# A change to a kernel

A Trainium2 kernel in raw Bass. Each change is traced through the code before it is run; then its result is given, and at the end why.

## The inputs

From the reference program:

~~~python
D_MODEL = 1024
BATCH = 1
SEQ = 512
DEPTH = 1
HEAD_DIM = 64
NORM_EPS = 1e-6
RWKV_HEADS = 8
RWKV_WIDTH = RWKV_HEADS * HEAD_DIM
LORA_DECAY = 64
LORA_AAA = 64
LORA_GATE = 128
RWKV_COLS = 3 * RWKV_WIDTH + LORA_DECAY + LORA_AAA + LORA_GATE
RWKV_SPLITS = (RWKV_WIDTH, 2 * RWKV_WIDTH, 3 * RWKV_WIDTH,
               3 * RWKV_WIDTH + LORA_DECAY, 3 * RWKV_WIDTH + LORA_DECAY + LORA_AAA)
RWKV_GN_EPS = 64e-5
CONV_WIDTH = 512
CONV_K = 3
CONV_COLS = 3 * CONV_WIDTH
ATTN_GROUPS = ((128, 1), (512, 4), (2048, 16))
HEADS_PER_GROUP = 4
ATTN_HEADS = HEADS_PER_GROUP * len(ATTN_GROUPS)
ATTN_WIDTH = ATTN_HEADS * HEAD_DIM
ATTN_COLS = 3 * ATTN_WIDTH
ATTN_OUT_WIDTH = HEADS_PER_GROUP * HEAD_DIM
ALIBI_MAX_EXP = 8.0
N_BRANCH = 3
GATE_COLS = N_BRANCH * D_MODEL
IN_COLS = RWKV_COLS + CONV_COLS + ATTN_COLS + GATE_COLS
IN_SPLITS = (RWKV_COLS, RWKV_COLS + CONV_COLS, RWKV_COLS + CONV_COLS + ATTN_COLS)
D_FF = ((8 * D_MODEL + 767) // 768) * 256
~~~

The reference program's inputs, by name, type and shape:

~~~text
x: float32 [1, 512, 1024]
norm_mix_pre: float32 [1, 1024]
norm_mix_post: float32 [1, 1024]
norm_ffn_pre: float32 [1, 1024]
norm_ffn_post: float32 [1, 1024]
w_in: float32 [1, 1024, 8704]
rwkv_mu: float32 [1, 1792]
rwkv_w0: float32 [1, 512]
rwkv_w_up: float32 [1, 64, 512]
rwkv_a0: float32 [1, 512]
rwkv_a_up: float32 [1, 64, 512]
rwkv_g_up: float32 [1, 128, 512]
rwkv_k_k: float32 [1, 512]
rwkv_k_a: float32 [1, 512]
rwkv_r_k: float32 [1, 8, 64]
rwkv_ln_w: float32 [1, 512]
rwkv_ln_b: float32 [1, 512]
conv_w: float32 [1, 3, 512]
w_branch: float32 [1, 1280, 1024]
w_out: float32 [1, 1024, 1024]
w_ffn_in: float32 [1, 1024, 5632]
w_ffn_out: float32 [1, 2816, 1024]
~~~

## The kernel

This version passes the check below. Parts that the changes do not touch are left out, as marked.

~~~python
import math
from contextlib import ExitStack
import concourse.bass as bass
from concourse import mybir
def hybrid_layer(nc, x, norm_mix_post, norm_ffn_pre, norm_ffn_post, w_in, rwkv_w_up, rwkv_a_up, rwkv_g_up,
                 rwkv_ln_w, rwkv_ln_b, w_branch, w_out, w_ffn_in, w_ffn_out, x_t, channel_params, out, spill):
    F = mybir.dt.float32
    R = mybir.dt.float32r
    I32 = mybir.dt.int32
    ALU = mybir.AluOpType
    ACT = mybir.ActivationFunctionType
    AX = mybir.AxisListType.X
    P = 128
    SEQ, D = x.shape[1], x.shape[2]
    NT = SEQ // P
    KT = D // P
    HD = 64
    RW = rwkv_ln_w.shape[1]
    NH = RW // HD
    NJ = RW // P
    CW = 512
    CJ = CW // P
    HG, NG, NK = 4, 3, 2
# ... lines 24 to 29 left out
    RT = 3 * NJ + 2
    GATE0 = w_in.shape[2] - 3 * D
    PROJ_T = GATE0 // P
    CONV_T = 0
    ATT_T = RT + 3 * CJ
    SPILL_CONV, SPILL_ATT, SPILL_GATE = 0, 3 * CJ, PROJ_T - RT
# ... lines 36 to 40 left out
    PITCH = SEQ + PAD
    LEVELS = 6
    SC = 256
    SLOT = KT * SC
    N_RWKV = RT * P // SC
# ... lines 46 to 54 left out
    S_FIN = S_OUT + N_OUT
# ... lines 56 to 60 left out
    C_W0 = C_MU + RT
    C_A0 = C_W0 + NJ
    C_KK = C_A0 + NJ
    C_KA = C_KK + NJ
# ... lines 65 to 75 left out
    with ExitStack() as ctx:
        top = [(nc.sbuf_base + 127) // 128 * 128]
        def size(shape):
            return (4 * math.prod(shape[1:]) + 31) // 32 * 32
        def fixed(name, shape, dt=F):
            t = nc.alloc_sbuf_tensor_at(name, shape, dt, offset=top[0])
            top[0] += size(shape)
            return t
        w_raw = fixed("w_raw", [P, 2, SLOT])
        w_hi = fixed("w_hi", [P, 2, SLOT], R)
        w_lo = fixed("w_lo", [P, 2, SLOT], R)
        AT_A = top[0]
        a_hi = fixed("a_hi", [P, KT, SEQ], R)
        a_lo = fixed("a_lo", [P, KT, SEQ], R)
        ident = fixed("ident", [P, P])
        causal_chunk = fixed("causal_chunk", [P, 4, HD])
        AT_RUN = top[0]
        chunk_run = fixed("chunk_run", [P, SEQ])
# ... lines 94 to 102 stand in the diff
        small = fixed("small", [P, 128])
        RESIDUE = (nc.sbuf_base + 127) // 128 * 128 % 512
        ARENA = top[0] + (RESIDUE - top[0]) % 512
        def arena(name, shape, offset, dt=F):
            assert ARENA + offset + size(shape) <= nc.sbuf_usable_end, (name, offset)
            return nc.alloc_sbuf_tensor_at(name, shape, dt, offset=ARENA + offset), offset + size(shape)
# ... lines 109 to 111 left out
        AT_S = up32(RT * PITCH * 4)
        AT_C = up32((RT + CJ) * PITCH * 4)
        AT_Q = up32(ATT_T * PITCH * 4)
        y_c, AT_TAIL = arena("y_c", [P, 2, SEQ], AT_YC)
        causal, _ = arena("causal", [P, 2, P], AT_Q)
        wide_mask, _ = arena("wide_mask", [P, LEVELS, HD], AT_Q + 4 * 2 * P)
# ... lines 118 to 122 left out
        b_hi, o = arena("b_hi", [P, KT, SEQ], (AT_Q + 4 * 5 * P + 511) // 512 * 512, R)
        b_lo, o = arena("b_lo", [P, KT, SEQ], o, R)
# ... lines 125 to 127 left out
        bias_win, _ = arena("bias_win", [P, HG, 2 * P], AT_YC)
        bias_dil, AT_ROWS = arena("bias_dil", [P, HG, 2 * P], AT_TAIL)
# ... lines 130 to 137 left out
        skip_f, _ = arena("skip_f", [P, P], AT_ROWS + 4 * 2 * NJ * P)
        weights, _ = arena("weights", [P, NK, SEQ], AT_TAIL)
# ... lines 140 to 144 left out
        yb_hi, o = arena("yb_hi", [P, CJ, SEQ], (up32((CONV_T + CJ) * PITCH4) + 511) // 512 * 512, R)
        yb_lo, _ = arena("yb_lo", [P, CJ, PITCH], CONV_T * PITCH4, R)
        pt_buf, o = arena("pt_buf", [P, 2, 2 * SEQ], o)
        ya_hi_last, o = arena("ya_hi_last", [P, 1, SEQ], o, R)
# ... lines 149 to 151 left out
        ya_hi_pair = nc.alloc_sbuf_tensor_at("ya_hi_pair", [P, 2, SEQ], R, offset=AT_LORA)
        ya_hi_next = nc.alloc_sbuf_tensor_at("ya_hi_next", [P, 1, SEQ], R, offset=AT_RUN)
# ... lines 154 to 158 left out
        xm, o = arena("xm", [P, RT, P], AT_Q)
        sig, e = arena("sig", [P, 2, NJ, P], o)
        wt, _ = arena("wt", [P, NH, HD], o)
        cum, o = arena("cum", [P, NJ, P], e)
        tt, _ = arena("tt", [P, NH, HD], e)
        prev, o = arena("prev", [P, NJ, P], o)
        ep, o = arena("ep", [P, NJ, P], o)
        kk, e = arena("kk", [P, NJ, P], o)
# ... lines 167 to 183 stand in the diff
        yc_lo, o = arena("yc_lo", [P, 2, SEQ], o, R)
        assert o <= ATT_T * PITCH4
        g_att, o = arena("g_att", [P, KT, SEQ], up32((ATT_T + 2) * PITCH4))
        tmp, o = arena("tmp", [P, 2, SEQ], o)
        merged, o = arena("merged", [P, KT, SEQ], o)
        g_ab, o = arena("g_ab", [P, 2, 2, 2, SEQ], max(o, AT_TAIL))
        assert o <= (AT_TAIL + 4 * (5 * NH * HD + NJ * P + 2 * RW) + 512 + 511) // 512 * 512
# ... lines 191 to 196 left out
        BLK, HALF = KT // 2 * P, SEQ // 2
# ... lines 198 to 200 left out
        for i in range(N_FORMS):
            t, o = arena(f"form_hi_{i}", [P, KT // 2, HALF], o, R)
            form_hi.append(t)
            t, o = arena(f"form_lo_{i}", [P, KT // 2, HALF], o, R)
            form_lo.append(t)
        AT_FORM = lambda i: 4 * FT * SEQ + i * 4 * KT * HALF
        x1, _ = arena("x1", [P, NT, D], o)
        squares, row_at = arena("squares", [P, D], AT_FORM(S3))
        row, _ = arena("row", [P, D], row_at)
        gain_ffn, _ = arena("gain_ffn", [P, D], AT_FORM(A22))
        f_hi, f_lo = [], []
        for i in range(2):
            t, o = arena(f"f_hi_{i}", [P, 2, SEQ], AT_FORM(i), R)
            f_hi.append(t)
            t, o = arena(f"f_lo_{i}", [P, 2, SEQ], o, R)
            f_lo.append(t)
        a_norm, _ = arena("a_norm", [P, KT, SEQ], 4 * SEQ * 6)
        s_raw, _ = arena("s_raw", [P, 4, KT // 2, HALF], 4 * SEQ * 14)
        f_gate = nc.alloc_sbuf_tensor_at("f_gate", [P, SEQ], F, offset=AT_RUN)
        f_silu = nc.alloc_sbuf_tensor_at("f_silu", [P, SEQ], F, offset=AT_RUN + 4 * SEQ)
        def turned_over(name, shape, offset, dt=F):
            assert offset + size(shape) <= 2 * 4 * KT * SEQ
            return nc.alloc_sbuf_tensor_at(name, shape, dt, offset=AT_A + offset), offset + size(shape)
        late_hi, o = turned_over("late_hi", [P, 2, 3 * BLK], 0, R)
        late_lo, o = turned_over("late_lo", [P, 2, 3 * BLK], o, R)
# ... lines 226 to 230 left out
        first_late_hi, _ = arena("first_late_hi", [P, 3 * BLK], 4 * SEQ * 8, R)
        first_late_lo, _ = arena("first_late_lo", [P, 3 * BLK], 4 * SEQ * 11, R)
        t12_raw = nc.alloc_sbuf_tensor_at("t12_raw", [P, 2 * BLK], F, offset=AT_RUN)
        t4_first, _ = arena("t4_first", [P, 2, BLK], 4 * SEQ * 18)
        t12_first, _ = arena("t12_first", [P, 2 * BLK], 4 * SEQ * 14)
        t12_second, _ = arena("t12_second", [P, 2 * BLK], 4 * SEQ * 16)
        x1_wide, o = arena("x1_wide", [P, NT, D], 0)
        z_gained, o = arena("z_gained", [P, 2, D], o)
        ps = ctx.enter_context(nc.psum_tensor("ps", [P, 8, SEQ], F))
        class Signal:
            def __init__(self, name, per=1):
                self.sem, self.per = ctx.enter_context(nc.semaphore(name)), per
            def at(self, turn=0, k=0):
                return turn * self.per + k + 1
        def sem(name):
            return ctx.enter_context(nc.semaphore(name))
        raw_loaded = [sem("raw_loaded_even"), sem("raw_loaded_odd")]
        hi_ready, lo_ready, slot_used = sem("hi_ready"), sem("lo_ready"), sem("slot_used")
# ... lines 249 to 255 stand in the diff
        root_x_ready, rstd_x_ready, a_ready = sem("root_x_ready"), sem("rstd_x_ready"), sem("a_ready")
        ln_loaded, spilled = sem("ln_loaded"), [sem("spilled_even"), sem("spilled_odd")]
        win_loaded, dil_loaded, conv_loaded = sem("win_loaded"), sem("dil_loaded"), sem("conv_loaded")
        conv_step, scores_read = sem("conv_step"), sem("scores_read")
# ... lines 260 to 272 left out
        a_hi_ready, a_lo_ready = sem("a_hi_ready"), sem("a_lo_ready")
        proj_out = sem("proj_out")
        v_turned, v_ready = sem("v_turned"), sem("v_ready")
        scores_done, scores_max, probs_ready = sem("scores_done"), sem("scores_max"), sem("probs_ready")
        probs_turned, probs_t_ready, pv_done = sem("probs_turned"), sem("probs_t_ready"), sem("pv_done")
# ... lines 278 to 287 stand in the diff
        mt_done, mt_ready = Signal("mt_done", NH // 2), Signal("mt_ready", NH // 2)
        pairs_ready, halves_ready = Signal("pairs_ready"), Signal("halves_ready")
        excess_done, excess_turned = Signal("excess_done", LEVELS - 1), Signal("excess_turned", LEVELS - 2)
        cross_done, cross_ready = Signal("cross_done"), Signal("cross_ready")
        w_done, w_ready = Signal("w_done"), Signal("w_ready")
        x_done, x_ready = Signal("x_done", 2), Signal("x_ready", 2)
        u_done, u_ready = Signal("u_done", 2), Signal("u_ready", 2)
        s_done, s_ready = Signal("s_done", 2), Signal("s_ready", 2)
        y_done = Signal("y_done", 2)
        y_mid, y_sq, y_var = Signal("y_mid"), Signal("y_sq"), Signal("y_var")
        y_std, y_ready, y_turned, y_a_ready = Signal("y_std"), Signal("y_ready"), Signal("y_turned"), Signal("y_a_ready")
# ... lines 299 to 309 left out
                self.sem, self.base = earlier, used
        def after_turns(signal):
            return Later(signal.sem, NT * signal.per)
        mix_loaded = [Later(second_loaded[i], 16) for i in range(2, 4)]
        plain_lo_landed = [[sem(f"plain_lo_landed_{b}_{half}") for half in range(2)] for b in range(2)]
# ... lines 315 to 329 stand in the diff
        late_hi_made = after_turns(ops_ready)
        late_neg_made = after_turns(g_ready)
        late_lo_first = after_turns(rk_ready)
        plain_neg = after_turns(y_a_ready)
        p1_done = after_turns(toks_done)
        q5_done = after_turns(toks_ready)
        c11_done = after_turns(bonus_done)
        u2_done = after_turns(pairs_ready)
        c12_done = after_turns(halves_ready)
        u3_done = after_turns(cross_done)
        c21_done = after_turns(cross_ready)
        p1_kept = after_turns(w_done)
        q5_kept = after_turns(w_ready)
        y_less = after_turns(y_mid)
        gate1_made = after_turns(y_std)
        f1_made = after_turns(y_turned)
        gate2_made = after_turns(u_done)
# ... lines 347 to 371 left out
        at = lambda h, c: c if h < NH // 2 else 1 - c
# ... lines 373 to 407 left out
        row_scale = g_up
# ... lines 409 to 428 left out
        row_diag = lora_up[:].rearrange("p (t c) -> p t c", t=NT)
# ... lines 430 to 435 left out
        class Chain:
            def __init__(self, eng, s):
                self.eng, self.sem, self.base, self.k, self.per, self.turn = eng, s, 0, 0, 0, 0
            def link(self, ins):
                self.k += 1
                ins.then_inc(self.sem, 1)
                self.eng.wait_ge(self.sem, self.turn * self.per + self.base + self.k)
            def loop(self, per):
                self.base, self.k, self.per = self.base + self.k, 0, per
            def begin(self, turn):
                self.turn, self.k = turn, 0
            def end(self, turns):
                assert self.k == self.per, (self.k, self.per)
                self.base, self.k, self.per, self.turn = self.base + self.per * turns, 0, 0, 0
        @block.sync
        def _(sp):
# ... lines 452 to 456 left out
            def load(n, parts):
                b = par(n)
# ... lines 459 to 462 left out
            def par(n):
                return par.b
            half8 = lambda b: w_raw[:, b].rearrange("p (k c) -> p k c", k=KT)
            half2 = lambda b: w_raw[:, b].rearrange("p (k c) -> p k c", k=2)
            xt = x_t.rearrange("(k p) t -> p k t", p=P)
            for i, (k0, k1) in enumerate(PIECES):
                sp.dma_start(x_ct[:, k0:k1], xt[:, k0:k1]).then_inc(piece_loaded[i], 16)
# ... lines 470 to 478 stand in the diff
            FIRST_LATE = S_REST - 3
            with sp.Fori(1, FIRST_LATE // 2, 1) as i:
                for b in range(2):
                    par.b = b
                    load(i * 2 + b, [(half8(b), wi2[i, b])])
            sd = spill.rearrange("t p s -> p t s")
            sp.wait_ge(xm_ready.sem, NT)
# ... lines 486 to 488 left out
            for n in range(FIRST_LATE, S_REST + 2):
                par.b = n % 2
                load(n, [(half8(par.b), wi[n])])
# ... lines 492 to 496 left out
            for n in range(S_REST + 2, N_WIN):
                par.b = n % 2
                load(n, [(half8(par.b), wi[n])])
# ... lines 500 to 502 left out
            def load_merge(g):
                par.b = S_MERGE[g] % 2
                load(S_MERGE[g], [(half8(par.b), wb[:, 0:2 * NJ, g * SC:(g + 1) * SC])])
# ... lines 506 to 510 left out
            par.b = S_ATT % 2
            load(S_ATT, [(half2(par.b), wb[:, 2 * NJ:BT, :])])
# ... lines 513 to 527 left out
            for m in range(N_OUT):
                par.b = (S_OUT + m) % 2
                load(S_OUT + m, [(half2(par.b), wo[m])])
# ... lines 531 to 539 left out
            for n in range(N_PLAIN):
                par.b = (S_FIN + n) % 2
                dst = w_raw[:, par.b].rearrange("p (k half c) -> p k half c", k=KT, half=2)
                if n == N_PLAIN - 1:
                    lo_summed(sp, n - 2)
                    for half in range(2):
                        sp.dma_start(dst[:, :, half], wf2[n, half]).then_inc(raw_loaded[par.b], 16)
                else:
                    load(S_FIN + n, [(dst[:, :, 0], wf2[n, 0]), (dst[:, :, 1], wf2[n, 1])])
            def mix_raw_free(s):
                sp.wait_ge(b_lo_made.sem, b_lo_made.base + s + 1)
                sp.wait_ge(t4_made.sem, t4_made.base + s + 1)
# ... lines 552 to 563 left out
            for m in range(N_FOUT):
                par.b = (S_FOUT + m) % 2
                if m < 2:
                    mix_raw_free(N_MIX - 2 + m)
                    sp.dma_start(half2(par.b), wd[m]).then_inc(raw_loaded[par.b], 16)
                else:
                    load(S_FOUT + m, [(half2(par.b), wd[m])])
# ... lines 571 to 589 left out
        def _(pool):
# ... lines 591 to 593 left out
            def low(n, b):
                pool.wait_ge(hi_ready, n + 1)
                for q in range(LO_PARTS):
                    c = slice(q * SLOT // LO_PARTS, (q + 1) * SLOT // LO_PARTS)
                    g.tensor_tensor(w_lo[:, b, c], w_raw[:, b, c], w_hi[:, b, c].bitcast(F), ALU.subtract).then_inc(lo_ready, 1)
            for i, (k0, k1) in enumerate(PIECES):
# ... lines 600 to 604 left out
                g.tensor_tensor(w_lo[:, 0, c], w_raw[:, 0, c], w_hi[:, 0, c].bitcast(F),
                                ALU.subtract).then_inc(piece_lo_ready if k1 < KT else lo_ready, 1 if k1 < KT else LO_PARTS)
# ... lines 607 to 674 left out
            def b_low(s):
                b = mix_buf(s)
                pool.wait_ge(b_hi_made.sem, b_hi_made.base + s + 1)
                g.tensor_tensor(w_lo[:, b, 0:2 * BLK], w_raw[:, b, 0:2 * BLK], w_hi[:, b, 0:2 * BLK].bitcast(F),
                                ALU.subtract).then_inc(b_lo_made.sem, 1)
            def t12_low(s):
                b = mix_buf(s)
                pool.wait_ge(t12_hi_made.sem, t12_hi_made.base + s + 1)
                g.tensor_tensor(w_lo[:, b, 2 * BLK:], t12_of(s)[:], w_hi[:, b, 2 * BLK:].bitcast(F),
                                ALU.subtract).then_inc(t12_lo_made.sem, 1)
# ... lines 685 to 711 left out
        def _(act):
# ... lines 713 to 715 left out
            def high(n, loaded, b):
# ... lines 717 to 719 left out
                s.copy(w_hi[:, b], w_raw[:, b]).then_inc(hi_ready, 1)
            def root_mean_square(src, junk, c, root, squared, n, done):
                s.activation(junk, src, ACT.Square, accum_out=stat[:, c:c + 1]).then_inc(squared, 1)
# ... lines 723 to 725 left out
            def z_root_of(t, turn, slots):
                if t < NT - 1:
                    act.wait_ge(z_tile_done, turn * (NT - 1) + t + 1)
                else:
                    act.wait_ge(slot_used, slots)
                root_mean_square(z_of(t), squares[:], S_Z + t, (S_SIGMA, S_Z)[turn] + t, z_squared, turn * NT + t + 1, z_root)
# ... lines 732 to 734 left out
            def high_turned(t):
                for half in range(2):
                    act.wait_ge(turned, 2 * t + half + 1)
                    s.copy(a_hi[:, 4 * half:4 * half + 4, t * P:(t + 1) * P], turned_half(t, half)).then_inc(h_hi_ready, 1)
            k0, k1 = PIECES[0]
            act.dma_start(params[:, 0:N_PARAMS], channel_params).then_inc(params_loaded, 16)
# ... lines 741 to 744 left out
            act.wait_ge(params_loaded, 16)
            for i, (k0, k1) in enumerate(PIECES):
                act.wait_ge(piece_loaded[i], 32)
                c = slice(k0 * SC, k1 * SC)
                s.copy(w_hi[:, 0, c], w_raw[:, 0, c]).then_inc(piece_hi_ready if k1 < KT else hi_ready, 1)
# ... lines 750 to 755 left out
                s.copy(w_hi[:, 1, c], w_raw[:, 1, c]).then_inc(second_hi_ready if k1 < KT else hi_ready, 1)
            for k in range(KT):
                if k >= 3:
                    act.wait_ge(sq_added, k - 2)
                s.activation(sq_x[:, k % 2] if k else sq_sum[:], x_ct[:, k], ACT.Square).then_inc(sq_made, 1)
# ... lines 761 to 765 left out
            for i in range(NT):
# ... lines 767 to 769 left out
                s.copy(a_hi[:, 2 * i:2 * i + 2], x_ct[:, 2 * i:2 * i + 2]).then_inc(a_hi_ready, 1)
# ... lines 771 to 773 left out
            def rwkv(T):
                def need(sig_, k=0):
                    act.wait_ge(sig_.sem, sig_.at(T, k))
                def next_high(turn, k):
                    n = N_RWKV + k + 2
                    high(turn * PER_T + n, raw_value(n, turn, PER_T), n % 2)
                def copy_tile(q):
# ... lines 781 to 789 left out
                    if 0 <= tile < 3 * AJ and tile % AJ >= 2:
                        s.copy(spill_buf[:, b, half].rearrange("p (r i) -> p r i", r=STRIDE),
                               sort_tokens(ps[:, 6 + half])).then_inc(spill_copied, 1)
                    else:
                        s.copy(spill_buf[:, b, half], ps[:, 6 + half]).then_inc(spill_copied, 1)
# ... lines 795 to 799 left out
                        next_high(T, k)
                def evacuate(q):
                    copy_tile(q)
                    if q % 2:
                        spill_pair(q)
# ... lines 805 to 816 stand in the diff
                s.copy(g_tok[:, 0:NH // 2], g_ps[:, 0:NH // 2])
                for b in range(2):
                    last = s.copy(g_tok[own[b], NH // 2:NH], g_ps[other[b], NH // 2:NH])
                last.then_inc(g_ready.sem, 1)
                need(ssq_ready)
                s.activation(sq[:], sq[:], ACT.Sqrt).then_inc(norm_ready.sem, 1)
# ... lines 823 to 825 left out
                need(sums_run)
                s.activation(ep[:], cum[:], ACT.Exp, scale=-DECAY)
                s.activation(prev[:], prev[:], ACT.Exp, scale=-DECAY)
                s.activation(cum[:], cum[:], ACT.Exp, scale=DECAY).then_inc(exps_ready.sem, 1)
                need(rec_v_turned)
                for c in range(2):
                    last = s.copy(uv[own[c], c], ps[own[c], 4].rearrange("p (h c) -> p h c", h=NH))
# ... lines 833 to 836 left out
                for c in range(2):
                    last = s.copy(bk_tok[:, c], ps[:, 4 + c].rearrange("p (h c) -> p h c", h=NJ))
# ... lines 839 to 844 left out
                for half in range(2):
                    r = slice(HD * half, HD * half + HD // 2)
                    last = s.copy(by_bank(wt[r, :, HD // 2:HD]), ps[r, 0:2, 0:P].rearrange("p a (h t) -> p a h t", h=NH // 2))
                last.then_inc(w_ready.sem, 1)
                for c in range(2):
                    parts = [(at(h0, c), slice(h0, h0 + NH // 2)) for h0 in (0, NH // 2)]
                    need(x_done, c)
                    for b, hs in parts:
                        r = other[b]
                        js = slice(hs.start // 2, hs.stop // 2)
                        last = s.copy(xs[r, hs].rearrange("p (j e) v -> p j e v", e=2),
# ... lines 856 to 858 left out
                    for b, hs in parts:
                        r = other[b]
                        for e, landed in ((0, r), (1, own[b])):
                            last = s.copy(uv[r, b, hs.start + e:hs.stop:2],
# ... lines 863 to 874 left out
                s.activation(y2[:], y1[:], ACT.Square).then_inc(y_sq.sem, 1)
# ... lines 876 to 888 left out
                s.copy(dst[:, 0:NJ // 2], src[:, 0:NJ // 2])
                for b in range(2):
                    last = s.copy(dst[:, NJ // 2:NJ, own[b]], src[:, NJ // 2:NJ, other[b]])
# ... lines 892 to 899 left out
            def keep(i):
# ... lines 901 to 907 left out
                s.copy(spill_buf[:, b, half], ps[:, LEFT_BANK[i]]).then_inc(spill_copied, 1)
# ... lines 909 to 922 left out
            def turned_copy(u):
# ... lines 924 to 927 left out
                s.copy(pt_buf[:, u % 2, 0:n], ps[:, 4:6].rearrange("p a b -> p (a b)")[:, 0:n]).then_inc(probs_t_ready, 1)
            act.wait_ge(conv_step, 5)
            act.wait_ge(y_a_ready.sem, NT)
            for t in range(2 * NJ):
                s.copy(y_hi(t), y_part(t)).then_inc(y_hi_ready, 1)
# ... lines 933 to 959 left out
            def gate_att(part):
                act.wait_ge(g_att_loaded[part], 16)
                c = slice(part * half, part * half + half)
                s.activation(g_att[:, c], g_att[:, c], ACT.Sigmoid).then_inc(g_att_ready, 1)
            def gates(g):
                act.wait_ge(g_ab_loaded[g % 2], 32 * (g // 2 + 1))
                s.activation(g_ab[:, g % 2], g_ab[:, g % 2], ACT.Sigmoid).then_inc(g_ab_ready, 1)
# ... lines 967 to 969 left out
            for t in range(2 * NJ, BT):
                act.wait_ge(y_c_ready, t - 2 * NJ + 1)
                s.copy(y_hi(t), y_part(t)).then_inc(y_hi_ready, 1)
# ... lines 973 to 977 left out
            for g in range(N_MERGE):
# ... lines 979 to 982 left out
                s.copy(a_hi[:, 2 * g:2 * g + 2], merged[:, 2 * g:2 * g + 2]).then_inc(merged_ready, 1)
# ... lines 984 to 1013 left out
            def form_high(f):
# ... lines 1015 to 1018 left out
                s.copy(form_hi[f][:], form_raw(f)).then_inc(form_hi_ready.sem, 1)
            def b_high(m):
# ... lines 1021 to 1026 left out
                s.copy(w_hi[:, b, 0:2 * BLK], w_raw[:, b, 0:2 * BLK]).then_inc(b_hi_made.sem, 1)
            def t12_high(m):
# ... lines 1029 to 1033 left out
                s.copy(w_hi[:, mix_buf(m), 2 * BLK:], t12_of(m)[:]).then_inc(t12_hi_made.sem, 1)
            def late_high(m):
# ... lines 1036 to 1041 left out
                s.copy(late_hi_of(m)[:, 0:2 * BLK], w_raw[:, b, 2 * BLK:]).then_inc(late_hi_made.sem, 1)
                if m >= N_LATE_DVE:
                    s.activation(late_lo[:, m % 2, 0:2 * BLK], w_raw[:, b, 2 * BLK:], ACT.Copy, scale=-1.0).then_inc(late_neg_made.sem, 1)
            def t4_high(m):
                act.wait_ge(t4_made.sem, t4_made.base + m + 1)
# ... lines 1047 to 1050 left out
                s.copy(late_hi_of(m)[:, 2 * BLK:], t4_of(m)).then_inc(t4_hi_made.sem, 1)
            def keep_p1(m):
# ... lines 1053 to 1057 left out
                s.copy(c11_ps(m), x_ps(m)).then_inc(p1_kept.sem, 1)
            def keep_q5(m):
# ... lines 1060 to 1064 left out
                s.copy(q5_sb[:, m % 2], y_ps(m)).then_inc(q5_kept.sem, 1)
# ... lines 1066 to 1075 left out
            def f_high(m):
# ... lines 1077 to 1082 left out
                s.copy(f_hi[m % 2][:], f_all[:, 2 * m:2 * m + 2]).then_inc(f_hi_ready, 1)
# ... lines 1084 to 1158 left out
        def _(dve):
# ... lines 1160 to 1170 left out
            dve.wait_ge(params_loaded, 16)
# ... lines 1172 to 1174 left out
            for k in range(KT):
                dve.wait_ge(b_hi_ready, k + 1)
                v.scalar_tensor_tensor(out=b_lo[:, k], in0=x_ct[:, k], scalar=pre[k], in1=b_hi[:, k].bitcast(F),
                                       op0=ALU.mult, op1=ALU.subtract).then_inc(b_lo_ready, 1)
                for i, (k0, k1) in enumerate(PIECES):
                    if k == k1 - 1:
# ... lines 1181 to 1186 left out
                        v.tensor_tensor(w_lo[:, 1, c], w_raw[:, 1, c], w_hi[:, 1, c].bitcast(F),
                                        ALU.subtract).then_inc(second_lo_ready if k1 < KT else lo_ready, 1 if k1 < KT else LO_PARTS)
# ... lines 1189 to 1203 left out
            def low_part(i):
                dve.wait_ge(a_hi_ready, i + 1)
                k = slice(2 * i, 2 * i + 2)
                v.tensor_tensor(a_lo[:, k], x_ct[:, k], a_hi[:, k].bitcast(F), ALU.subtract).then_inc(a_lo_ready, 1)
            MIXED_AFTER = {N_RWKV - 3: (0, 2 * NJ), N_RWKV - 2: (2 * NJ, 3 * NJ), N_RWKV - 1: (3 * NJ, RT)}
            def mix_tokens(T, j0, j1):
# ... lines 1210 to 1221 left out
                for dst, (before, now) in parts:
                    last = v.tensor_tensor(dst, before, now, ALU.subtract)
                link(last)
                link(v.tensor_tensor(xm[:, js], xm[:, js], over(params[:, C_MU + j0:C_MU + j1], (P, j1 - j0, P)), ALU.mult))
# ... lines 1226 to 1280 left out
            mix_tokens(0, *MIXED_AFTER[N_RWKV - 1]).then_inc(xm_ready.sem, 1)
# ... lines 1282 to 1308 left out
            def rwkv(T):
                def need(sig_, k=0):
                    dve.wait_ge(sig_.sem, sig_.at(T, k))
                r_, k_, v_ = xm[:, 0:NJ], xm[:, NJ:2 * NJ], xm[:, 2 * NJ:3 * NJ]
                four = (P, NJ, P)
# ... lines 1314 to 1320 stand in the diff
                low_j, high_j = slice(0, NJ // 2), slice(NJ // 2, NJ)
                v.tensor_tensor(sig[:, :, low_j], z[:, :, low_j], base[:, :, low_j].broadcast_to((P, 2, NJ // 2, P)), ALU.add)
# ... lines 1323 to 1331 stand in the diff
                                          sig[:, 0].rearrange("p j t -> p (j t)"), 0.0, ALU.mult, ALU.add))
                v.tensor_tensor(prev[:], cum[:], sig[:, 0], ALU.subtract).then_inc(sums_run.sem, 1)
                link(v.tensor_tensor(k2[:], sig[:, 1], par(C_KA), ALU.mult))
                link(v.tensor_tensor(k2[:], k2[:], par(C_OMKA), ALU.add))
                link(v.tensor_tensor(k2[:], k2[:], k_, ALU.mult))
                need(norm_ready)
                link(v.reciprocal(sq[:], sq[:]))
                link(v.tensor_tensor(kk[:], kk[:], sq[:], ALU.mult))
                link(v.tensor_tensor(sq[:], kk[:], sig[:, 1], ALU.mult))
                need(exps_ready)
# ... lines 1342 to 1344 left out
                v.tensor_tensor(bkd[:, :, HD:HD + P], sq[:], cum[:], ALU.mult)
                v.scalar_tensor_tensor(out=ar[:, :, HD:HD + P], in0=kk[:], scalar=-1.0, in1=prev[:], op0=ALU.mult,
# ... lines 1347 to 1349 left out
                for c in range(2):
                    to = small[:, 64 + 8 * c:72 + 8 * c].rearrange("p (j h) -> p j h", h=2)
                    for j, js in ((0, low_j), (NJ // 2, high_j)):
                        v.tensor_tensor(to[:, js], ends[:, at(2 * j, c), js].broadcast_to((P, NJ // 2, 2)),
                                        head_ones[:, ::HD].unsqueeze(1).broadcast_to((P, NJ // 2, 2)), ALU.mult)
                link(v.tensor_tensor(rk[:], r_, k2[:], ALU.mult))
                v.tensor_tensor(rk[:], rk[:], par(C_RK), ALU.mult).then_inc(rk_ready.sem, 1)
# ... lines 1357 to 1414 left out
                else:
                    mix_tokens(T + 1, 0, RT).then_inc(xm_ready.sem, 1)
# ... lines 1417 to 1467 left out
            def softmax_input(p):
# ... lines 1469 to 1485 left out
                for u in (2 * p, 2 * p + 1):
                    pb = p_buf[:, u % 4].rearrange("p (n c) -> p n c", c=2 * P)
                    top = top_of(kind)[:, :, u % HG]
# ... lines 1489 to 1493 left out
                    v.tensor_scalar(less_top(u), top, -1.0, None, ALU.mult).then_inc(scores_max, 1)
            def low_parts(t0, t1):
                for t in range(t0, t1):
                    dve.wait_ge(y_hi_ready, t + 1)
                    v.tensor_tensor(y_lo(t), y_part(t), y_hi(t).bitcast(F), ALU.subtract).then_inc(y_lo_ready, 1)
# ... lines 1499 to 1517 left out
            v.tensor_tensor(token_blocks(weights[row4, 1]), unsort(ps[row4, 1]), token_blocks(top4),
                            ALU.subtract).then_inc(mix_max, 1)
# ... lines 1520 to 1543 left out
            for g in range(N_MERGE):
# ... lines 1545 to 1556 left out
                v.tensor_tensor(a_lo[:, 2 * g:2 * g + 2], pair, a_hi[:, 2 * g:2 * g + 2].bitcast(F), ALU.subtract).then_inc(a_lo_ready, 1)
# ... lines 1558 to 1576 left out
            def low_turned(t):
                for half in range(2):
# ... lines 1579 to 1581 left out
                    v.tensor_tensor(a_lo[:, k, c], turned_half(t, half), a_hi[:, k, c].bitcast(F), ALU.subtract).then_inc(h_lo_ready, 1)
# ... lines 1583 to 1635 left out
            def form_low(f):
                dve.wait_ge(form_hi_ready.sem, form_hi_ready.base + FORM_ORDER.index(f) + 1)
                v.tensor_tensor(form_lo[f][:], form_raw(f), form_hi[f][:].bitcast(F), ALU.subtract).then_inc(form_lo_made.sem, 1)
            def mixed_forms():
                dve.wait_ge(a_normed.sem, a_normed.base + 4)
                late_1, late_2 = a_norm[:, K1, LATE], a_norm[:, K2, LATE]
                v.tensor_tensor(s_block[S1], late_1, late_2, ALU.subtract).then_inc(s_made.sem, 1)
                dve.wait_ge(s_made.sem, s_made.base + 1)
                v.tensor_tensor(s_block[S2], s_block[S1], a_block[A11], ALU.subtract).then_inc(s_made.sem, 1)
                v.tensor_tensor(s_block[S3], a_block[A11], late_1, ALU.subtract).then_inc(s_made.sem, 1)
# ... lines 1646 to 1649 left out
            def t12(s):
                dve.wait_ge(mix_loaded[s % 2].sem, mix_loaded[s % 2].base + 32 * (s // 2 + 1))
                if s > 2:
                    dve.wait_ge(t12_lo_made.sem, t12_lo_made.base + s)
                    dve.wait_ge(t4_made.sem, t4_made.base + s)
# ... lines 1655 to 1660 left out
            def t4(s):
# ... lines 1662 to 1664 left out
                v.tensor_tensor(t4_of(s), t12_of(s)[:, BLK:], raw_block(s, 1), ALU.add).then_inc(t4_made.sem, 1)
            def t4_low(s):
                dve.wait_ge(t4_hi_made.sem, t4_hi_made.base + s + 1)
                v.tensor_tensor(late_lo_of(s)[:, 2 * BLK:], t4_of(s), late_hi_of(s)[:, 2 * BLK:].bitcast(F),
                                ALU.subtract).then_inc(t4_lo_made.sem, 1)
            def first_late_low(s):
                dve.wait_ge(late_hi_made.sem, late_hi_made.base + s + 1)
                v.tensor_tensor(late_lo_of(s)[:, 0:2 * BLK], w_raw[:, mix_buf(s), 2 * BLK:], late_hi_of(s)[:, 0:2 * BLK].bitcast(F),
                                ALU.subtract).then_inc(late_lo_first.sem, 1)
            def less_u2(s):
                dve.wait_ge(u2_done.sem, u2_done.base + s + 1)
                dve.wait_ge(q5_kept.sem, q5_kept.base + s + 1)
                v.tensor_tensor(y_ps(s), q5_sb[:, s % 2], x_ps(s), ALU.subtract).then_inc(y_less.sem, 1)
# ... lines 1678 to 1681 left out
            def up_of_2(s):
# ... lines 1683 to 1685 left out
                v.tensor_tensor(up_2[:], q5_sb[:, s % 2], x_ps(s), ALU.subtract).then_inc(up2_made.sem, 1)
# ... lines 1687 to 1691 left out
            def f_low(m):
                dve.wait_ge(f_hi_ready, m + 1)
                v.tensor_tensor(f_lo[m % 2][:], f_all[:, 2 * m:2 * m + 2], f_hi[m % 2][:].bitcast(F),
                                ALU.subtract).then_inc(f_lo_ready, 1)
# ... lines 1696 to 1766 left out
        def _(pe):
            t_ = nc.tensor
            def three(dst, w0, w1, a0, a1, first, last):
                t_.matmul(dst, w0, a0, start=first, stop=False)
                t_.matmul(dst, w0, a1, start=False, stop=False)
                return t_.matmul(dst, w1, a0, start=False, stop=last)
# ... lines 1773 to 1799 left out
            def turn_wide(t):
                for half in range(2):
# ... lines 1802 to 1804 left out
                    for k in range(KT // 2):
                        c = slice((4 * half + k) * P, (4 * half + k + 1) * P)
                        last = t_.transpose(ps[:, turn_bank(t, half), k * P:(k + 1) * P], x1_wide[:, t, c], ident[:])
# ... lines 1808 to 1816 left out
            for _ in range(N_WARM):
                t_.matmul(ps[:, 7, 0:P], all_ones[:], all_ones[:], start=True, stop=True)
# ... lines 1819 to 1821 left out
            for i, (k0, k1) in enumerate(PIECES):
                if i < TOGETHER:
# ... lines 1824 to 1826 left out
                    for m, c in enumerate(halves):
                        t_.matmul(ps[:, m], wh[:, k, c], b_hi[:, k], start=k == 0, stop=False)
                    pe.wait_ge(piece_lo_ready, i + 1)
                    for m, c in enumerate(halves):
                        t_.matmul(ps[:, m], wl[:, k, c], b_hi[:, k], start=False, stop=False)
                    pe.wait_ge(b_lo_ready, k + 1)
                    for m, c in enumerate(halves):
                        t_.matmul(ps[:, m], wh[:, k, c], b_lo[:, k], start=False, stop=False)
# ... lines 1835 to 1849 left out
            t_.matmul(ps[:, 6], all_ones[:], sq_sum[:], start=True, stop=True).then_inc(sum_done, 1)
            for n in range(2, N_RWKV):
                if n >= 3:
                    pe.wait_ge(proj_out, n - 2)
                if n == N_UNSCALED:
                    pe.wait_ge(a_lo_ready, NT)
# ... lines 1856 to 1862 stand in the diff
                def heads(t, h):
                    r = slice(HD * (h % 2), HD * (h % 2) + HD)
                    return t[r, h // 2]
                def part(h, half):
                    return ps[own[lands(h, half)], h // 4, h % 4 * (HD // 2):(h % 4 + 1) * (HD // 2)]
                steps = iter(range(2 * PER_T * KT * 3))
                def fill_steps(count):
                    for _ in range(count):
# ... lines 1871 to 1880 left out
                        last = t_.matmul(ps[:, 6 + half], w[:, kt, half * P:(half + 1) * P], a,
# ... lines 1882 to 1886 left out
                def loras(turn):
                    pe.wait_ge(lora_ready.sem, lora_ready.at(turn))
                    for j in range(NJ):
                        c = slice(j * P, (j + 1) * P)
                        for half in range(2):
# ... lines 1892 to 1899 stand in the diff
                        last = t_.transpose(ps[:, 4, j * P:(j + 1) * P], xm[:, 2 * NJ + j], ident[:])
                    last.then_inc(rec_v_turned.sem, 1)
                if T == 0:
                    fill(10)
                    loras(0)
                fill(2 if T == 0 else 6)
# ... lines 1906 to 1913 stand in the diff
                for dst, src in ((4, bkd[:, :, 0:P]), (5, bkd[:, :, P:2 * P])):
                    for j in range(NJ):
                        last = t_.transpose(ps[:, dst, j * P:(j + 1) * P], src[:, j], ident[:])
                last.then_inc(toks_done.sem, 1)
                need(g_ready)
                for j in range(NJ):
                    for c in range(2):
                        for h in (2 * j, 2 * j + 1):
                            col = j % 2 * 2 * P + c * P
                            last = t_.matmul(ps[:, mt_bank(h), col:col + P], heads(bkd, h)[:, c * P:(c + 1) * P],
# ... lines 1924 to 1931 left out
                for h in range(NH):
                    for half in range(2):
                        col = NJ * HD + h // 2
                        last = t_.matmul(ps[own[half], 3 + h % 2, col:col + 1], heads(rk, h)[:, own[half]],
                                         head_ones[own[h % 2], HD * (h % 2):HD * (h % 2) + 1], start=True, stop=True)
                last.then_inc(bonus_done.sem, 1)
                for h, half in FOUR_TILES:
                    last = t_.matmul(ps[own[lands(h, half)], h // 4, h % 4 * HD:(h % 4 + 1) * HD], mt[own[half], h, 2 - half],
                                     tt[own[half], h], start=True, stop=True)
                last.then_inc(excess_done.sem, 1)
                for h in range(NH):
                    for b in range(2):
                        last = t_.matmul(y_of(other[b], h, b), mt[own[b], h, 1 + b], uv[own[b], b, h], start=(h < 2), stop=False,
# ... lines 1945 to 1948 left out
                for lv in range(1, LEVELS - 1):
                    need(excess_turned, lv - 1)
                    for h, half in FOUR_TILES:
                        last = t_.matmul(part(h, half), wt[own[half], h], qb[own[half], h], start=True, stop=True)
                    last.then_inc(excess_done.sem, 1)
                    fill_steps(10 if lv < LEVELS - 2 else 4)
                def state_product(c):
                    for h in range(NH):
                        b = at(h, c)
                        for half in range(2):
                            col = b * P + half * HD
                            last = t_.matmul(y_of(own[half], h, b), heads(ar, h)[:, col:col + HD], state[own[h % 2], h // 2, h % 2],
# ... lines 1961 to 1963 left out
                for h, half in FOUR_TILES:
                    last = t_.matmul(part(h, half), mt[own[half], h, 2 - half], tt[own[half], h, 0:HD // 2], start=True, stop=True)
# ... lines 1966 to 1968 left out
                for h, half in TILES:
                    last = t_.matmul(ps[HD * half:HD * half + HD // 2, h // 4, h % 4 * (HD // 2):(h % 4 + 1) * (HD // 2)],
# ... lines 1971 to 1977 left out
                for c in range(2):
# ... lines 1979 to 1986 left out
                    for h in HEADS:
                        ru = other[at(h, c)]
                        lands_at = own[at(h, c)] if h % 2 else ru
                        last = t_.matmul(ps[lands_at, h % 2, h // 2 * HD:(h // 2 + 1) * HD], wt[ru, h], xs[ru, h], start=True, stop=True)
# ... lines 1991 to 1993 left out
                    for h in range(NH if (T, c) != (NT - 1, 1) else 0):
                        r, b = own[h % 2], at(h, c)
                        last = t_.matmul(ps[r, 1, h // 2 * HD:(h // 2 + 1) * HD], bk_tok[:, b, h // 2, r], uv[:, b, h],
# ... lines 1997 to 1999 left out
                    for h in HEADS:
                        b = at(h, c)
                        last = t_.matmul(y_of(own[b], h, b), mt[:, h, 3 * b], uv[:, b, h],
# ... lines 2003 to 2227 left out
            n, par = S_FIN + 1, (S_FIN + 1) % 2
# ... lines 2229 to 2233 left out
            by_channel(n, par, 2 * par, a_hi, a_lo, (1,)).then_inc(slot_used, 1)
# ... lines 2235 to 2253 left out
            def p1(s):
                form_ready(s, A11)
                pe.wait_ge(b_lo_made.sem, b_lo_made.base + s + 1)
# ... lines 2257 to 2370 left out
~~~

## The check

Each version is built for the chip and then run in the instruction-level simulator with its race detector on. The run must end, and the outputs must be finite and agree with the reference within bounds. A version can fail by a data race, a semaphore race, a deadlock, NaN or inf, wrong values, a read of memory that it has not written, or a refusal by the build. The simulator fills memory that was never written with NaN and refuses most reads of bytes that still belong to an earlier tile.

## Change 1, to the kernel above

~~~diff
--- before.py
+++ after.py
@@ -94,9 +94,11 @@
         head_rows = nc.alloc_sbuf_tensor_at("head_rows", [P, 2 * P], F, offset=top[0])
         level_mask = fixed("level_mask", [P, LEVELS, HD // 2])
         ident_pair = fixed("ident_pair", [P, HD])
+        head_ones_r = nc.alloc_sbuf_tensor_at("head_ones_r", [P, P], R, offset=top[0])
         head_ones = fixed("head_ones", [P, P])
         AT_LORA = top[0]
         lora_up = fixed("lora_up", [P, RW])
+        g_up_lo = nc.alloc_sbuf_tensor_at("g_up_lo", [P, RW], R, offset=top[0])
         g_up = fixed("g_up", [P, RW])
         params = fixed("params", [P, 68])
         stat = fixed("stat", [P, 64])
@@ -167,17 +169,22 @@
         qb, _ = arena("qb", [P, NH, HD // 2], o)
         sq, o = arena("sq", [P, NJ, P], e)
         xs, _ = arena("xs", [P, NH, HD], e)
+        gate_hi, e = arena("gate_hi", [P, P], o, R)
+        gate_lo, _ = arena("gate_lo", [P, P], e, R)
         k2, e = arena("k2", [P, NJ, P], o)
         ar, o = arena("ar", [P, NJ, 2 * P], e)
         bkd, o = arena("bkd", [P, NJ, 2 * P], o)
         uv, o = arena("uv", [P, 2, NH, HD], o)
         assert o <= AT_YC, (o, AT_YC)
+        sq_hi, _ = arena("sq_hi", [P, SEQ], AT_TAIL, R)
         rk, o = arena("rk", [P, NJ, P], AT_TAIL)
         state, o = arena("state", [P, NJ, 2, HD], o)
         g_tok, o = arena("g_tok", [P, NH, HD], o)
         y1, o = arena("y1", [P, NH, HD], o)
+        sq_lo, _ = arena("sq_lo", [P, SEQ], o, R)
         y2, o = arena("y2", [P, NH, HD], o)
-        ln_wb, o = arena("ln_wb", [P, 2, RW], o + 4 * NJ * P)
+        g_up_hi, o = arena("g_up_hi", [P, RW], o, R)
+        ln_wb, o = arena("ln_wb", [P, 2, RW], o)
         y_a, _ = arena("y_a", [P, NJ, SEQ], (o + 512 + 511) // 512 * 512)
         ya_lo, o = arena("ya_lo", [P, NJ, SEQ], (o + 512 + 511) // 512 * 512, R)
         yc_hi, o = arena("yc_hi", [P, 2, SEQ], (AT_C + 511) // 512 * 512, R)
@@ -249,7 +256,7 @@
         piece_loaded = [sem(f"piece_loaded_{i}") for i in range(len(PIECES))]
         second_loaded = [sem(f"second_loaded_{i}") for i in range(len(PIECES) - 1)] + [raw_loaded[1]]
         second_hi_ready, second_lo_ready = sem("second_hi_ready"), sem("second_lo_ready")
-        params_loaded, ups_loaded = sem("params_loaded"), sem("ups_loaded")
+        params_loaded, ups_ready = sem("params_loaded"), sem("ups_ready")
         piece_hi_ready, piece_lo_ready = sem("piece_hi_ready"), sem("piece_lo_ready")
         b_hi_ready, b_lo_ready, ones_ready = sem("b_hi_ready"), sem("b_lo_ready"), sem("ones_ready")
         sq_made, sq_added, sum_done = sem("sq_made"), sem("sq_added"), sem("sum_done")
@@ -278,10 +285,10 @@
         o_ready, stats_turned = sem("o_ready"), sem("stats_turned")
         mix_max, mix_exp, mix_den, spread = sem("mix_max"), sem("mix_exp"), sem("mix_den"), sem("spread")
         y_c_ready = sem("y_c_ready")
-        xm_ready, lora_ready, gate_ready = Signal("xm_ready"), Signal("lora_ready"), Signal("gate_ready")
+        xm_ready, lora_ready, gate_then_hi = Signal("xm_ready"), Signal("lora_ready"), Signal("gate_then_hi", 2)
         z_done, g_done = Signal("z_done"), Signal("g_done")
-        z_ready, sig_ready, sums_run, exps_ready = Signal("z_ready"), Signal("sig_ready"), Signal("sums_run"), Signal("exps_ready")
-        kk_ready, sq_ready, ssq_done, ssq_ready = Signal("kk_ready"), Signal("sq_ready"), Signal("ssq_done"), Signal("ssq_ready")
+        z_then_sq_lo, sig_ready, sums_run, exps_ready = Signal("z_then_sq_lo", 2), Signal("sig_ready"), Signal("sums_run"), Signal("exps_ready")
+        kk_then_gate_lo, sq_then_hi, ssq_done, ssq_ready = Signal("kk_then_gate_lo", 2), Signal("sq_then_hi", 2), Signal("ssq_done"), Signal("ssq_ready")
         norm_ready, ops_ready, g_ready, rk_ready = Signal("norm_ready"), Signal("ops_ready"), Signal("g_ready"), Signal("rk_ready")
         toks_done, toks_ready, bonus_done = Signal("toks_done"), Signal("toks_ready"), Signal("bonus_done")
         rec_v_turned, rec_v_kept = Signal("rec_v_turned"), Signal("rec_v_kept")
@@ -315,15 +322,15 @@
         late_lo_landed = [Later(sem(f"late_lo_landed_{i}"), 0) for i in range(2)]
         a_normed = after_turns(xm_ready)
         s_made = after_turns(lora_ready)
-        form_hi_ready = after_turns(gate_ready)
+        form_hi_ready = after_turns(gate_then_hi)
         form_lo_made = after_turns(z_done)
         b_hi_made = after_turns(g_done)
-        b_lo_made = after_turns(z_ready)
+        b_lo_made = after_turns(z_then_sq_lo)
         t1_made = after_turns(sig_ready)
         t2_made = after_turns(sums_run)
         t3_made = after_turns(exps_ready)
-        t4_made = after_turns(kk_ready)
-        t12_hi_made = after_turns(sq_ready)
+        t4_made = after_turns(kk_then_gate_lo)
+        t12_hi_made = after_turns(sq_then_hi)
         t12_lo_made = after_turns(ssq_done)
         t4_hi_made = after_turns(ssq_ready)
         t4_lo_made = after_turns(norm_ready)
@@ -470,9 +477,9 @@
                 if i > 0:
                     sp.dma_start(half8(0)[:, k0:k1], wi[0][:, k0:k1]).then_inc(piece_loaded[i], 16)
                 sp.dma_start(half8(1)[:, k0:k1], wi[1][:, k0:k1]).then_inc(second_loaded[i], 16)
-            sp.dma_start(lora_up[0:HD, :], rwkv_w_up[0]).then_inc(ups_loaded, 16)
-            sp.dma_start(lora_up[HD:P, :], rwkv_a_up[0]).then_inc(ups_loaded, 16)
-            sp.dma_start(g_up[:], rwkv_g_up[0]).then_inc(ups_loaded, 16)
+            sp.dma_start(lora_up[0:HD, :], rwkv_w_up[0]).then_inc(ups_ready, 16)
+            sp.dma_start(lora_up[HD:P, :], rwkv_a_up[0]).then_inc(ups_ready, 16)
+            sp.dma_start(g_up[:], rwkv_g_up[0]).then_inc(ups_ready, 16)
             sp.dma_start(ln_wb[:, 0], rwkv_ln_w.broadcast_to((P, RW))).then_inc(ln_loaded, 16)
             sp.dma_start(ln_wb[:, 1], rwkv_ln_b.broadcast_to((P, RW))).then_inc(ln_loaded, 16)
             wi2 = w_in[0].rearrange("(k p) (n two c) -> n two p k c", p=P, c=SC, two=2)
@@ -805,12 +812,18 @@
                 def lora_inputs(turn):
                     act.wait_ge(xm_ready.sem, xm_ready.at(turn))
                     s.activation(xm[0:HD, RT - 2], xm[0:HD, RT - 2], ACT.Tanh).then_inc(lora_ready.sem, 1)
-                    s.activation(xm[:, RT - 1], xm[:, RT - 1], ACT.Sigmoid).then_inc(gate_ready.sem, 1)
+                    s.activation(xm[:, RT - 1], xm[:, RT - 1], ACT.Sigmoid).then_inc(gate_then_hi.sem, 1)
+                    act.wait_ge(gate_then_hi.sem, gate_then_hi.at(turn))
+                    s.copy(gate_hi[:], xm[:, RT - 1]).then_inc(gate_then_hi.sem, 1)
                 if T == 0:
+                    act.wait_ge(ups_ready, 48)
+                    s.copy(g_up_hi[:], g_up[:]).then_inc(ups_ready, 1)
                     lora_inputs(0)
-                need(kk_ready)
-                s.activation(sq[:], kk[:], ACT.Square).then_inc(sq_ready.sem, 1)
-                need(z_ready)
+                need(kk_then_gate_lo)
+                s.activation(sq[:], kk[:], ACT.Square).then_inc(sq_then_hi.sem, 1)
+                need(sq_then_hi)
+                s.copy(sq_hi[:], sq[:].rearrange("p j t -> p (j t)")).then_inc(sq_then_hi.sem, 1)
+                need(z_then_sq_lo)
                 s.activation(sig[:], sig[:], ACT.Sigmoid).then_inc(sig_ready.sem, 1)
                 need(g_done)
                 g_ps = ps[:, 2].rearrange("p (h c) -> p h c", h=NH)
@@ -1314,7 +1327,12 @@
                 def par(c, n=NJ):
                     return over(params[:, c:c + n], (P, n, P))
                 need(xm_ready)
-                v.tensor_tensor(kk[:], k_, par(C_KK), ALU.mult).then_inc(kk_ready.sem, 1)
+                v.tensor_tensor(kk[:], k_, par(C_KK), ALU.mult).then_inc(kk_then_gate_lo.sem, 1)
+                if T == 0:
+                    dve.wait_ge(ups_ready, 49)
+                    v.tensor_tensor(g_up_lo[:], g_up[:], g_up_hi[:].bitcast(F), ALU.subtract).then_inc(ups_ready, 1)
+                need(gate_then_hi, 1)
+                v.tensor_tensor(gate_lo[:], xm[:, RT - 1], gate_hi[:].bitcast(F), ALU.subtract).then_inc(kk_then_gate_lo.sem, 1)
                 need(z_done)
                 z = ps[:, 0:2].rearrange("p a (j t) -> p a j t", j=NJ)
                 base = params[:, C_W0:C_W0 + 2 * NJ].rearrange("p (a j) -> p a j", a=2).unsqueeze(3)
@@ -1323,9 +1341,12 @@
                 for b in range(2):
                     last = v.tensor_tensor(sig[:, :, high_j, own[b]], z[:, :, high_j, other[b]],
                                            base[:, :, high_j].broadcast_to((P, 2, NJ // 2, HD)), ALU.add)
-                last.then_inc(z_ready.sem, 1)
+                last.then_inc(z_then_sq_lo.sem, 1)
+                need(sq_then_hi, 1)
+                v.tensor_tensor(sq_lo[:], sq[:].rearrange("p j t -> p (j t)"), sq_hi[:].bitcast(F),
+                                ALU.subtract).then_inc(z_then_sq_lo.sem, 1)
                 need(ssq_done)
-                need(sq_ready)
+                need(sq_then_hi)
                 v.tensor_scalar(sq[:], ps[:, 3].rearrange("p (j t) -> p j t", j=NJ), 1e-12, None, ALU.max).then_inc(ssq_ready.sem, 1)
                 need(sig_ready)
                 link(v.tensor_tensor_scan(cum[:].rearrange("p j t -> p (j t)"), chunk_run[:],
@@ -1856,7 +1877,7 @@
                 ahi, alo = (b_hi, b_lo) if n < N_UNSCALED else (a_hi, a_lo)
                 by_channel(n, n % 2, 2 * (n % 3), ahi, alo).then_inc(slot_used, 1)
             pe.wait_ge(consts_ready, 1)
-            pe.wait_ge(ups_loaded, 48)
+            pe.wait_ge(ups_ready, 48)
             def rwkv(T):
                 def need(sig_, k=0):
                     pe.wait_ge(sig_.sem, sig_.at(T, k))
@@ -1892,8 +1913,13 @@
                             last = t_.matmul(ps[:, half, c], lora_up[own[half], c], xm[own[half], RT - 2], start=True, stop=True)
                     last.then_inc(z_done.sem, 1)
                 def gate(turn):
-                    pe.wait_ge(gate_ready.sem, gate_ready.at(turn))
-                    t_.matmul(ps[:, 2], xm[:, RT - 1], g_up[:], start=True, stop=True).then_inc(g_done.sem, 1)
+                    pe.wait_ge(gate_then_hi.sem, gate_then_hi.at(turn, 1))
+                    pe.wait_ge(ups_ready, 49)
+                    t_.matmul(ps[:, 2], gate_hi[:], g_up_hi[:], start=True, stop=False)
+                    pe.wait_ge(ups_ready, 50)
+                    t_.matmul(ps[:, 2], gate_hi[:], g_up_lo[:], start=False, stop=False)
+                    pe.wait_ge(kk_then_gate_lo.sem, kk_then_gate_lo.at(turn, 1))
+                    t_.matmul(ps[:, 2], gate_lo[:], g_up_hi[:], start=False, stop=True).then_inc(g_done.sem, 1)
                 def turn_v(turn):
                     pe.wait_ge(xm_ready.sem, xm_ready.at(turn))
                     for j in range(NJ):
@@ -1906,8 +1932,10 @@
                 if T == 0:
                     gate(0)
                     turn_v(0)
-                need(sq_ready)
-                t_.matmul(ps[:, 3], head_ones[:], sq[:].rearrange("p j t -> p (j t)"), start=True, stop=True).then_inc(ssq_done.sem, 1)
+                need(sq_then_hi, 1)
+                t_.matmul(ps[:, 3], head_ones_r[:], sq_hi[:], start=True, stop=False)
+                need(z_then_sq_lo, 1)
+                t_.matmul(ps[:, 3], head_ones_r[:], sq_lo[:], start=False, stop=True).then_inc(ssq_done.sem, 1)
                 fill(28 if T == 0 else 30)
                 need(ops_ready)
                 need(rec_v_kept)
~~~

### Trace

1. Hunks in diff order.
- Names: `head_ones_r` (R) on the bytes of `head_ones`; `g_up_lo` (R) on the bytes of `g_up`.
- Arena: `gate_hi`, `gate_lo` (512 bytes each) on `k2`; `sq_hi` (2048) on `rk`; `sq_lo` (2048) on `y2`; `g_up_hi` (2048) in the former gap before `ln_wb`.
- Semaphores: `ups_loaded` becomes `ups_ready`; gate, z, kk and sq signals become two per turn.
- `after_turns` lines follow the renames.
- SP: three loads increment `ups_ready`.
- ACT: copies to `g_up_hi`, `gate_hi`, `sq_hi`.
- DVE: subtractions to `g_up_lo`, `gate_lo`, `sq_lo`.
- PE: gate in bank 2 becomes three R matmuls; the sum of squares in bank 3 becomes two.

2. Space. `RW` = 512, `NJ` = 4, `NH` = 8. Formerly `ln_wb` began at `o + 4 * NJ * P`, which is o + 2048. Now `g_up_hi` takes 2048 and `ln_wb` begins at o. The address is the same, so `y_a` and the later assert do not move. `k2` still starts at the `o` after `sq`, because `gate_hi` only reassigns `e`, and `k2` then resets it. Nothing grows.

3. `ups_ready` values. Three DMAs give 48. ACT waits 48, copies, giving 49. DVE waits 49, subtracts, giving 50. PE waits 48, then 49, then 50. The ACT increment cannot exist before all 48, nor the DVE one before 49, so no wait can be met by a mixed set. The full increment is the landing signal the Trainium skill's DMA page asks for.

4. `g_up_lo` in place. `v.tensor_tensor(g_up_lo[:], g_up[:], g_up_hi[:].bitcast(F), ALU.subtract)` writes exactly the bytes it reads, element for element. `tensor_tensor` has no two-port mode on one source, so there is no split-half order. ACT's read of `g_up` ended before 49. PE no longer reads `g_up` as the gate operand. Later turns reuse both halves without rewriting, and the copies stand under `if T == 0`.

5. Two-count signals. `at(turn, k)` = 2·turn + k + 1. Turn 0: gate sigmoid 1, `gate_hi` 2; turn 1: 3 and 4; turn 3: 7 and 8. `need(kk_then_gate_lo)` in turn 3 is 7, and the PE wait `at(turn, 1)` is 8. During the turns each semaphore is raised by one engine only: gate and sq by ACT, kk and z by DVE. ACT and DVE are strict FIFO. `after_turns` uses `NT * signal.per` = 8, equal to the total. Counts agree.

6. Is the same-engine read after write covered? ACT: sigmoid, `act.wait_ge(gate_then_hi.sem, gate_then_hi.at(turn))`, copy. Square, `need(sq_then_hi)`, copy. DVE: `gate_lo` waits on `gate_then_hi` count 2, which also covers the sigmoid result. `sq_lo` waits on `sq_then_hi` count 2. All are waited.

7. Turn 0 for a cycle. ACT: ups, sigmoid, `gate_hi`, then `need(kk_then_gate_lo)`. DVE: kk (count 1), ups 49, `g_up_lo`, `gate_lo`, then `need(z_done)`. PE: `loras(0)`, fill, `gate(0)` waiting on `gate_lo`, `turn_v`, then the squares. DVE's sum into `sig` needs `loras` only, then `sq_lo` needs `sq_hi`, which ACT makes before waiting on z. PE's last wait is met. No cycle.

8. Later turns. `gate(T + 1)`'s placement on PE, `lora_inputs(T + 1)`'s on ACT, and whatever follows `mix_tokens(T + 1, 0, RT)` on DVE are left out. The gate formerly needed ACT's sigmoid, hence `xm_ready` of T + 1. Now it also needs DVE to pass `kk` of T + 1. A cycle would require DVE to have work after that `mix_tokens` that depends on PE work after the gate; the printed lines show no such work.

9. `gate_hi` and `gate_lo` over `k2`. Reuse by `k2` in turn T: DVE first does `need(ssq_done)`. That PE increment stands after `gate(0)` in turn 0, and matmuls complete in program order, so both operands are read. In later turns the gate of T feeds `g_done`; if it is issued ahead of that turn's square sum, the same line closes it, though the call itself is left out. Reverse direction: ACT writes `gate_hi` of T + 1 after `xm_ready` of T + 1, which DVE raises after the waited `link` that read `k2` for `rk`. Turn 0 also overlays `b_lo`; `xm_ready` follows the last projection's mixing, so `b_lo` is finished.

10. `gate_hi` rewritten while the previous gate reads it? ACT passes `need(g_done)` of T inside `rwkv(T)`, and `g_done` sits on the third matmul, which also waited for `gate_lo`. Both readers are closed, if the next `lora_inputs` follows that line; it needs `xm_ready` of T + 1, which comes from DVE's turn T.

11. `sq_hi` over `rk`. `rk` of T − 1 is read by the PE bonus matmuls; ACT waits on later PE signals of that turn, such as `need(x_done, c)`, before reaching turn T. `rk` of T is written after `need(ssq_done)`. Closed on both sides.

12. `sq_lo` over `y2`. ACT writes `y2` as `Square` of `y1`; the readers of `y2` are in omitted lines. The variance is apparently read on DVE, which then precedes DVE's own `sq_lo`. Within turn T, `y2` is written after the square-sum matmuls. If PE transposed from `y2` after the next `loras`, a race could arise; the printed lines do not show that. This remains open in one direction.

13. `g_up_hi` first write. ACT needs only `ups_ready` 48. Could an early buffer, `x_ct` say, lie in the old gap? Its allocation is left out. ACT writes in `rwkv(0)`, after its earlier copies in program order. PE's `pe.wait_ge(a_lo_ready, NT)` orders DVE's `a_lo` writes and their `x_ct` reads before later projections, whose slot releases ACT's weight copies would need. Those waits are left out. The exposure is limited, not proved absent.

14. Operands of the R matmuls. `gate_hi`, `g_up_hi`, `g_up_lo`, `gate_lo`, `sq_hi`, `sq_lo` are all written under R names, the same form as `a_hi` and `a_lo`. `head_ones_r` has no printed writer under its own name; the bytes come from `head_ones`, ordered by `consts_ready` before `rwkv`. The values are zeros and ones, exact in any rounding. Addresses are fixed by offset, so the memory is written. The Trainium skill does not say whether a build demands an R producer, and no printed check refuses it.

15. Banks. Bank 2 opens with `start=True`, then two accumulations, no other PE matmul in between; bank 3 likewise with two. The PSUM page says a first matmul clears the bank's bits and later ones add, so both sums hold. N = 512 fits one bank. DVE and ACT read only after `g_done` and `ssq_done`, both on the last matmul.

16. Values. hi·hi + hi·lo + lo·hi drops only lo·lo. The square sum uses ones times hi plus lo, losing almost nothing. `sq` is overwritten by `ALU.max` only after `ssq_done`, behind `sq_lo`.

17. Weighing. No certain fault was met. The riskiest access is `gate_hi` on `k2`, closed by `need(ssq_done)`. The residual risks are the R alias without an R writer, the early `g_up_hi` write, `sq_lo` on `y2`, and the unseen later gate call. The forecast is that this version will pass.

Verdict before the run: it passes the check (chance of passing: 73 in 100).

### Result

The version read memory that it had not written, or went out of bounds.

~~~text
RuntimeError: Attempt to read data for sbuf tensor head_ones_r_60 (id: 17) accessed memory that's potentially conflicting with
  - head_ones_61 (line 81, 
~~~

## Trying a fix

The message stops a read of `head_ones_r_60` because its bytes conflict with `head_ones_61`; the rest is cut off. Change 1 allocates `head_ones_r` at `top[0]` just before `fixed("head_ones", ...)`, so both names hold the same 512 bytes per partition. No printed line writes `head_ones_r`, yet `t_.matmul(ps[:, 3], head_ones_r[:], sq_hi[:], ...)` reads it. Order through `consts_ready` cannot give the second name a write. A repair that keeps the second name needs one before that read, while DVE and the bonus matmuls still read `head_ones`. Copying in place would take the bytes from them. The third 512 bytes of `k2` are free beside `gate_hi` and `gate_lo`, so ACT can write the copy there each turn. `g_up_lo` has its own DVE write.

~~~diff
--- before.py
+++ after.py
@@ -95,5 +95,4 @@
         level_mask = fixed("level_mask", [P, LEVELS, HD // 2])
         ident_pair = fixed("ident_pair", [P, HD])
-        head_ones_r = nc.alloc_sbuf_tensor_at("head_ones_r", [P, P], R, offset=top[0])
         head_ones = fixed("head_ones", [P, P])
         AT_LORA = top[0]
@@ -171,5 +170,6 @@
         xs, _ = arena("xs", [P, NH, HD], e)
         gate_hi, e = arena("gate_hi", [P, P], o, R)
-        gate_lo, _ = arena("gate_lo", [P, P], e, R)
+        gate_lo, e = arena("gate_lo", [P, P], e, R)
+        head_ones_r, _ = arena("head_ones_r", [P, P], e, R)
         k2, e = arena("k2", [P, NJ, P], o)
         ar, o = arena("ar", [P, NJ, 2 * P], e)
@@ -822,4 +822,7 @@
                 need(kk_then_gate_lo)
                 s.activation(sq[:], kk[:], ACT.Square).then_inc(sq_then_hi.sem, 1)
+                if T == 0:
+                    act.wait_ge(consts_ready, 1)
+                s.copy(head_ones_r[:], head_ones[:])
                 need(sq_then_hi)
                 s.copy(sq_hi[:], sq[:].rearrange("p j t -> p (j t)")).then_inc(sq_then_hi.sem, 1)
~~~

The matmuls now read bytes written under their own name: the copy precedes the `sq_hi` copy on ACT, whose count PE awaits. `k2` is rewritten only after `ssq_done`, and ACT reaches the next copy after `kk_then_gate_lo` of that turn. No count or space total changes. Risks are the left-out definition of `consts_ready` and faults the stop hid, chiefly `sq_lo` over `y2` and later `gate` calls. Passing is more likely than not. Chance of passing: 77 in 100.

The patched version passed the check.

The run confirms that a written R copy satisfies the check; the patched version was not run on a chip. The patch only quiets the check: both matmuls receive the values of `head_ones`, as before. In exchange, ACT makes one more copy each turn and waits for `consts_ready` in turn 0. No run tested that wait alone, so its need is not proven.

## Why change 1 failed

The deciding rule comes from the stated check: the simulator refuses most reads of bytes that still belong to another tensor, this matmul's among them, so such a read must go through a name under which the bytes were written, whatever the address. Before the change, the square-sum matmul read `head_ones[:]` itself, behind `pe.wait_ge(consts_ready, 1)`, so it used the name that held the bytes. The message shows only the checker objecting; a chip would read the same bytes through either name (not run).

The trace in hindsight. Step 14 reached the place and closed it wrongly. It noted that `head_ones_r` "has no printed writer under its own name", then concluded "Addresses are fixed by offset, so the memory is written", and turned to whether an R producer is demanded. That assumed the check follows addresses. The check's own sentence, that the simulator "refuses most reads of bytes that still belong to an earlier tile", already pointed the other way. A comparison with `g_up_lo` in step 4, which DVE does write, would have shown the difference.

The same step calls the values "zeros and ones", though no printed line fills `head_ones`; that was assumed. Step 17 listed "the R alias without an R writer" only as a residual risk and still forecast a pass. The other residual risks there, early `g_up_hi`, `sq_lo` on `y2` and the unseen later gate call, stand unchanged in the patched version, which passed.

To carry over. When a change allocates a second tensor over another's bytes, whether for a different dtype or not, look for a write under the new name before each read, with no write under the other name in between; without one this simulator refuses most such reads, even where the bytes themselves were written under the old name.
